# A change to a kernel

A Trainium2 kernel in Tile. Each change is traced through the code before it is run; then its result is given, and at the end why.

## The inputs

From the reference program:

~~~python
D_MODEL = 1024
BATCH = 1
SEQ = 512
DEPTH = 2
EPS = 1e-6
NEG_INF = -1e30
FORCED_SCORE = 1e9
NSA_HEADS = 8
NSA_KV_GROUPS = 2
NSA_HEAD_DIM = 64
CMP_BLOCK = 32
CMP_STRIDE = 16
CMP_HIDDEN = 256
SEL_BLOCK = 64
SEL_TOP_N = 16
WINDOW = 512
NSA_Q_BLOCK = 64
MLA_HEADS = 8
MLA_Q_RANK = 256
MLA_KV_RANK = 128
MLA_NOPE_DIM = 64
MLA_ROPE_DIM = 32
MLA_V_DIM = 64
ROPE_THETA = 10000.0
ATTN_Q_BLOCK = 128
REL_BUCKETS = 32
REL_MAX_DIST = 128
CONV_WIDTH = 3
D_FF = 2816
N_EXPERTS = 8
TOP_K = 2
D_FF_EXPERT = 1408
MOE_ROW_BLOCK = 256
NSA_Q_W = NSA_HEADS * NSA_HEAD_DIM
NSA_KV_W = NSA_KV_GROUPS * NSA_HEAD_DIM
NSA_GATE_W = NSA_HEADS * 3
EVEN_IN_SIZES = (NSA_Q_W,) + (NSA_KV_W,) * 6 + (NSA_GATE_W, MLA_Q_RANK, MLA_KV_RANK, MLA_ROPE_DIM)
EVEN_IN_W = sum(EVEN_IN_SIZES)
MIX_OUT_W = NSA_HEADS * NSA_HEAD_DIM + MLA_HEADS * MLA_V_DIM
DEPTH_2 = 1
CHUNK = 64
D_MIX = D_MODEL
LRU_WIDTH = D_MIX // 4
LRU_HEADS = 4
LRU_HEAD_DIM = LRU_WIDTH // LRU_HEADS
CONV_WIDTH_2 = 4
def setup_inputs(seed=0):
    out = dict(first_inputs(seed))
    for name, value in second_inputs(seed + 1).items():
        if name != "x":
            out[name + "_2"] = value
    return out
def setup_inputs(seed=0):
    import zlib
    import numpy as np
    out = dict(_drawn_inputs(seed))
    spreads = {}
    factors = {'nsa_q_norm': 6.854,
     'nsa_k_norm': 3.498,
     'mla_cq_norm': 3.376,
     'mla_ckv_norm': 3.224,
     'mla_q_norm': 4.216,
     'mla_k_norm': 4.639,
     'moe_b_router': 2.858,
     'norm1_g_2': 3.114,
     'lru_ba_2': 64.0,
     'lru_bx_2': 22.343,
     'lru_norm_g_2': 15.873,
     'fox_qnorm_g_2': 7.646,
     'fox_knorm_g_2': 7.891,
     'fox_norm_g_2': 14.781,
     'rwkv_w2_2': 8.0,
     'rwkv_a0_2': 5.802,
     'rwkv_kk_2': 145.45,
     'rwkv_ka_2': 6.065,
     'rwkv_ln_g_2': 33.444,
     'rwkv_ln_b_2': 35.089,
     'norm2_g_2': 3.843,
     'router_gb_2': 36.051,
     'router_eb_2': 37.465,
     'conv_b_2': 2.739}
    for name, (base, spread) in spreads.items():
        noise = np.random.default_rng([zlib.crc32(name.encode()), seed]).standard_normal(out[name].shape)
        drawn = base * np.exp(spread * noise) if base else spread * noise
        out[name] = jnp.asarray(drawn.astype(out[name].dtype))
    for name, factor in factors.items():
        out[name] = (out[name] * factor).astype(out[name].dtype)
    return out
~~~

## The kernel

This version passes the check below. Parts that the changes do not touch are left out, as marked.

~~~python
import math
from contextlib import ExitStack
import numpy as np
import concourse.bacc as bacc
import concourse.bass as bass
import concourse.tile as tile
from concourse import mybir
from concourse.bass_utils import run_bass_kernel_spmd
F32 = mybir.dt.float32
F32R = mybir.dt.float32r
BF = mybir.dt.bfloat16
I32 = mybir.dt.int32
AF = mybir.ActivationFunctionType
OP = mybir.AluOpType
# ... lines 15 to 17 left out
D = 1024
# ... lines 19 to 28 left out
class Consts:
# ... lines 30 to 32 left out
    def add(self, group, name, arr):
        arr = np.asarray(arr, np.float32)
        full = np.zeros((128, arr.shape[1]), np.float32)
        full[: arr.shape[0]] = arr
        ps = self.parts.setdefault(group, [])
        self.off[name] = (group, sum(x.shape[1] for x in ps), arr.shape[0], arr.shape[1])
        ps.append(full)
    def arrays(self):
        return {"c_" + g: np.ascontiguousarray(np.concatenate(ps, 1)) for g, ps in self.parts.items()}
def t5_bucket_np(dist):
    n = np.maximum(dist, 0)
# ... lines 44 to 51 stand in the diff
    c.add("base", "ident", np.eye(128))
    c.add("base", "ones", np.ones((128, 128)))
    c.add("base", "bones", (p[:, None] // 64 == p[None, :] // 64))
# ... lines 55 to 66 left out
    oh = np.zeros((33, 640))
    d = np.arange(640) - 127
    oh[t5_bucket_np(d), np.arange(640)] = 1
    oh[:, d < 0] = 0
    oh[32, d < 0] = NEG
    c.add("ev0", "oh", oh)
# ... lines 73 to 84 left out
    c.add("rw", "hsel16", sel.reshape(128, 384))
    c.add("b2t", "hselT16", selT.reshape(128, 1024))
    c.add("b2", "uincl", p[:, None] <= p[None, :])
    same = p[:, None] // 64 == p[None, :] // 64
    c.add("rw", "cstrict", same & (p[:, None] < p[None, :]))
    c.add("rw", "cincl", same & (p[:, None] <= p[None, :]))
# ... lines 91 to 95 left out
    c.add("rw", "lev", lev.reshape(128, 768))
    c.add("rw", "rmask", np.tile(np.arange(512) % 64 != 0, (128, 1)))
    c.add("rw", "id64", (p[:, None] % 64 == np.arange(64)[None, :]))
    c.add("moe", "ustrict", p[:, None] < p[None, :])
# ... lines 100 to 106 stand in the diff
        first = np.cumsum(caps) - caps
        c.add("moe", "shift" + n, np.tile(np.stack([shift, shift + 10000 * late, first - shift]).reshape(-1), (128, 1)))
# ... lines 109 to 114 stand in the diff
    def __init__(self, tc, A, C):
        self.tc = tc
        self.nc = tc.nc
        self.A = A
        self.C = C
        self.es = ExitStack()
        self.dbg = {}
    def pool(self, name, bufs=1, space=None, es=None, side=None):
        kw = {} if space is None else {"space": space}
        if side is not None:
            kw["side"] = side
        return (es or self.es).enter_context(self.tc.tile_pool(name=name, bufs=bufs, **kw))
# ... lines 127 to 142 left out
        src = self.A["c_" + group]
# ... lines 144 to 146 left out
    def c(self, name):
        g, o, r, n = self.C.off[name]
        return self.cts[g][:r, o:o + n]
    def mm_t(self, n=512):
        return self.mmp.tile([128, 512], F32, name="mm")
# ... lines 152 to 156 left out
        self.plan, self.wi, self.loaded, self.ready, self.limit, self.depth = plan, 0, [], [], len(plan), 3
# ... lines 158 to 177 left out
        (src, unit), raw = self.plan[i], self.loaded[i]
# ... lines 179 to 187 left out
    def widen(self, pool, n, end):
        self.more = (pool, len(self.loaded), end, n)
        self.depth = n + 3
        self.load_ahead()
# ... lines 192 to 208 left out
        mm(ps, ah, bh, start=start, stop=False)
        mm(ps, ah, bl, start=False, stop=False)
        mm(ps, al, bh, start=False, stop=stop)
    def plan_block1(self):
        A = self.A
# ... lines 214 to 231 left out
        A = self.A
# ... lines 233 to 238 left out
        A, p, num = self.A, [], self.numbers(15)
# ... lines 240 to 261 left out
    def gemm_cm(self, xh, xl, KT, tiles, consume, early=None, mid=None):
        units = []
        tiles = list(tiles if not isinstance(tiles, int) else range(tiles))
        if early:
            units = self.wnext() + self.wnext()
            pss = [self.mm_t() for _ in range(4)]
            order = list(early) + [k for k in range(KT) if k not in early]
# ... lines 269 to 298 left out
        for tb in range(4):
# ... lines 300 to 312 left out
    class Norm:
        def __init__(self, P, g, tp, outp, split=True, rb=None):
# ... lines 315 to 339 left out
        def tok(self, out):
# ... lines 341 to 346 left out
        src = self.A[name]
# ... lines 348 to 350 left out
    def ev_mix(self, plan):
        nc, tc, A = self.nc, self.tc, self.A
        with ExitStack() as es:
# ... lines 354 to 358 left out
            rtok = cv.tile([128, 4], F32, name="rtok")
            rb = cv.tile([128, 512], F32, name="nrb")
            vdram = tc.dram_tile([8, 640], F32, name="vdram")
            with ExitStack() as es2:
                xp = self.pool("ev_x", 1, es=es2)
                X = xp.tile([128, 8, 512], F32, name="X0")
# ... lines 365 to 377 left out
                oh = self.c("oh")
# ... lines 379 to 461 left out
    class Attn:
        def __init__(self, P, es, tps, lag, share, side=None):
# ... lines 464 to 496 left out
        def soft(self, score, bias, rscale, ab, qb):
# ... lines 498 to 503 left out
            p = self.pp.tile([128, 512], F32, name="P")
# ... lines 505 to 513 left out
            rs = rscale(ab, qb) if rscale else None
# ... lines 515 to 517 left out
        def turn(self, ps, abs_, qb, pts, vget, O, first, last, done):
# ... lines 519 to 534 left out
            def late():
# ... lines 536 to 543 left out
        nc, A = self.nc, self.A
# ... lines 545 to 589 left out
            tb_ = wt.tile([128, H, 16], F32, name="tb")
# ... lines 591 to 594 left out
            tb_ = wt.tile([128, H, 16], F32, name="tb")
# ... lines 596 to 598 left out
        for tb in range(4):
# ... lines 600 to 836 left out
    def proj_res(self, oh, ol, X, xres, g, tp, outp, split=True):
# ... lines 838 to 851 left out
        nc, A = self.nc, self.A
# ... lines 853 to 882 left out
    def block1_dense(self, oh, ol, dbg=None):
        nc, A = self.nc, self.A
        self.vp = self.pool("vp", 1)
        self.tp = self.pool("tp", 3)
        self.es_x = ExitStack()
        X = self.pool("xp", 1, es=self.es_x).tile([128, 8, 512], F32, name="X")
        self.X = X
# ... lines 890 to 901 left out
    def conv(self, nm, tp):
        nc, A = self.nc, self.A
        xh, xl, rb = nm.xh, nm.xl, nm.rb
        with ExitStack() as es:
# ... lines 906 to 909 left out
            keep = {}
# ... lines 911 to 947 left out
    def mix2(self, nm):
        nc, tc, A = self.nc, self.tc, self.A
        xh, xl, rb = nm.xh, nm.xl, nm.rb
        ident, ones = self.c("ident"), self.c("ones")
        tp = self.tp
        hs = (slice(0, 64), slice(64, 128))
        with ExitStack() as es:
            cv = self.pool("b2", 1, es=es)
            rtok = cv.tile([128, 4], F32, name="rtok2")
# ... lines 957 to 982 left out
                    p = tp.tile([128, 516], F32, name="pr", bufs=2)
# ... lines 984 to 992 left out
                    sq = tp.tile([128, 516], F32, name="pr", bufs=2)[:, :512]
# ... lines 994 to 1007 left out
            y, f = [tp.tile([128, 516], F32, name="pr", bufs=2)[:48, :512] for j in range(2)]
# ... lines 1009 to 1049 left out
                t = tp.tile([128, 516], F32, name="pr", bufs=2)[:48, :512]
# ... lines 1051 to 1085 left out
        ps = self.aux_t()
# ... lines 1087 to 1097 left out
        nc, A = self.nc, self.A
# ... lines 1099 to 1175 left out
        nc, A = self.nc, self.A
# ... lines 1177 to 1182 left out
    def rwkv_pre(self, j, pr, sm, V, W, out, rp):
# ... lines 1184 to 1190 left out
        cs = slice(j * 128, j * 128 + 128)
        be, kap = [rp.tile([128, 512], F32, name=n) for n in ("be", "kap")]
# ... lines 1193 to 1197 left out
        with ExitStack() as es:
            pre = self.pool("rwp", 1, es=es)
            a, kk, kn, c_, e2, sw = [pre.tile([128, 512], F32, name=n) for n in ("a_", "kk", "kn", "c_", "e2", "sw")]
            T = lambda: self.tp.tile([128, 512], F32, name="t512")
# ... lines 1202 to 1236 left out
            def tok(src):
# ... lines 1238 to 1241 left out
            p4 = tok(al)
# ... lines 1243 to 1250 left out
    def rwkv_main(self, st, sm, V, W, out, g2, bank):
# ... lines 1252 to 1257 left out
        j, be, kap, ar, wc, vtok, bhtok, khtok, RH, bon = [st[n] for n in (
            "j", "be", "kap", "ar", "wc", "vtok", "bhtok", "khtok", "RH", "bon")]
# ... lines 1260 to 1262 left out
        cs = slice(j * 128, j * 128 + 128)
        AT, X = [self.whp.tile([128, 1024], F32R, name="whi").bitcast(F32).rearrange("p (n t) -> p n t", n=8) for i in range(2)]
# ... lines 1265 to 1325 left out
        for ab in range(2):
# ... lines 1327 to 1330 left out
            p4 = ps.rearrange("p (t c) -> p t c", t=4)
# ... lines 1332 to 1347 left out
        for half in range(2):
            gps, hps = bank(), bank()
            for ab in range(2):
                for c in range(half, 8, 2):
                    tb, rs, n, co = c // 2, hs[half], ab * 4 + c // 2, slice(c * 64, c * 64 + 64)
# ... lines 1353 to 1370 left out
        ps = bank()
# ... lines 1372 to 1377 left out
        ps = bank()
        nc.tensor.matmul(ps, bones, o, start=True, stop=True)
# ... lines 1380 to 1382 left out
        ps = bank()
        nc.tensor.matmul(ps, bones, sq, start=True, stop=True)
        pg = bank()
        nc.tensor.matmul(pg, lw[:, 2, cs], sm, start=True, stop=True)
# ... lines 1387 to 1392 left out
    def proj_moe(self, oh, ol, X, g, wname, bname, gname, pool, keep=None, early=None):
        nc, tc, A = self.nc, self.tc, self.A
        n = A[wname].shape[2]
        ident, tp = self.c("ident"), self.tp
        ep = ExitStack()
        pj = self.pool("pj", 1, es=ep, side="right")
        w = pj.tile([128, 8, n], F32, name="rw")
        b = pj.tile([128, n], F32, name="rbias")
        gb = pj.tile([128, 1024], F32, name="gb")
        nc.gpsimd.dma_start(w, A[wname])
        nc.gpsimd.dma_start(b, A[bname])
        nc.gpsimd.dma_start(gb, A[gname])
# ... lines 1405 to 1410 stand in the diff
        def logits(m):
            for tb in range(4):
                nc.tensor.matmul(L_ps[:, tb * n:tb * n + n], X[:, m, tb * 128:tb * 128 + 128], w[:, m], start=m == 0 and tb == 0, stop=False,
                                 skip_group_check=True)
        def rows(m):
            ps = self.aux_t()
            for tb in range(4):
                ts = slice(tb * 128, tb * 128 + 128)
                nc.tensor.transpose(ps[:, ts], X[:, m, ts], ident)
            cs = slice(m * 128, m * 128 + 128)
            p4 = ps.rearrange("p (t c) -> p t c", t=4)
# ... lines 1422 to 1428 stand in the diff
            if m:
                logits(m - 1)
# ... lines 1431 to 1436 left out
        self.gemm_cm(oh, ol, 8, 8, consume, early)
        logits(7)
        for i, t in enumerate((acc, sq[7])):
# ... lines 1440 to 1443 left out
        rtok = pool.tile([128, 4], F32, name="rtok")
        nc.vector.tensor_scalar(y, L_ps[:, 4 * n:4 * n + 4], 1.0 / D, EPS, op0=OP.mult, op1=OP.add)
        self.rsqrt(rtok, y, pool)
        rows(7)
        L = pool.tile([128, 4, n], F32, name="L")
        for tb in range(4):
# ... lines 1450 to 1452 left out
    def top2(self, L, pool, name):
        nc = self.nc
        v8 = pool.tile([128, 4, 8], F32, name=name + "v")
        i8 = pool.tile([128, 4, 8], mybir.dt.uint32, name=name + "i")
        for tb in range(4):
            nc.vector.max(v8[:, tb], L[:, tb])
        for tb in range(4):
# ... lines 1460 to 1463 left out
        w = pool.tile([128, 2, 4], F32, name="w12")
# ... lines 1465 to 1470 left out
    def onehots(self, i8, ids, NE, pool, name):
        oh = []
        for j in range(2):
            m = pool.tile([128, 4, NE], BF, name=f"{name}{j}")
            self.nc.vector.tensor_tensor(m, ids[:, 0:NE].unsqueeze(1).broadcast_to([128, 4, NE]),
                                         i8[:, :, j:j + 1].broadcast_to([128, 4, NE]), OP.is_equal)
            oh.append(m)
        return oh
    def by_length(self, i8, NE, pool):
        nc = self.nc
        ps = self.aux_t()[:, 0:NE]
        for j, m in enumerate(self.onehots(i8, self.c("iotaE"), NE, pool, "Q")):
# ... lines 1483 to 1486 left out
        index = pool.tile([128, NE], mybir.dt.uint32, name="lindex")
        order = pool.tile([128, NE], mybir.dt.uint32, name="lorder")
        nc.vector.scalar_tensor_tensor(key, ps, -16.0, self.c("iotaE")[:, 0:NE], OP.mult, OP.add)
        if NE == 16:
            nc.vector.tensor_copy(key[:, 0:FIXED], self.c("fixed"))
        for i in range(NE // 8):
            h = slice(8 * i, 8 * i + 8)
# ... lines 1494 to 1496 left out
            nc.vector.max_index(index[:, h], v8[:, h], key)
        put = lambda o, i: nc.vector.tensor_copy(o, i)
# ... lines 1499 to 1512 stand in the diff
        for j, m in enumerate(oh):
            nc.tensor.matmul(p3[:, 0:4], self.cbf[:, 0], m, start=j == 0, stop=False, skip_group_check=True)
# ... lines 1515 to 1525 stand in the diff
        Rk = pool.tile([128, 4, NE], F32, name="Rk")
        nc.vector.tensor_tensor(Rk, p3[:, 0:4], shift[:, 1:2].broadcast_to([128, 4, NE]), OP.add)
        cf = pool.tile([128, 1], F32, name="cntf")
        ci = pool.tile([128, 1], I32, name="cnti")
        tot = pool.tile([128, NE], F32, name="tot")
        nc.vector.tensor_tensor(tot, p3[:, 4], shift[:, 0], OP.add)
# ... lines 1532 to 1544 stand in the diff
            r = pool.tile([128, 4], F32, name=f"dr{j}")
            rc = pool.tile([128, 4], F32, name=f"drc{j}")
            di = pool.tile([128, 4], I32, name=f"di{j}")
            ok = pool.tile([128, 4], F32, name=f"dok{j}")
            nc.vector.tensor_tensor(t, Rk, oh[j], OP.mult)
            nc.vector.tensor_reduce(r, t, AX.X, OP.add)
            nc.vector.tensor_tensor(t, shift[:, 2:3].broadcast_to([128, 4, NE]), oh[j], OP.mult)
            nc.vector.tensor_reduce(rc, t, AX.X, OP.add)
            nc.vector.tensor_scalar(ok, r, float(C), None, op0=OP.is_lt)
            nc.vector.scalar_tensor_tensor(rc, rc, -last, r, OP.add, OP.add)
# ... lines 1555 to 1569 stand in the diff
        cnt = nc.values_load(ci[0:1, 0:1], min_val=0, max_val=S)
        with tc.If(cnt > C), ExitStack() as es:
            p = self.pool("spill", 1, es=es)
            with tc.For_i(0, NE) as e:
                rwe = p.tile([128, 8], F32, name="rwe")
                nc.sync.dma_start(rwe, rw[bass.ds(e, 1)].rearrange("e p c -> p (e c)"))
                sel = p.tile([128, 4, NB, 128], F32, name="sel")
                WT = p.tile([128, NB, 512], F32, name="WT")
                for b in range(NB):
                    rb_ = p.tile([128, 4], F32, name="rb_")
                    nc.vector.tensor_scalar(rb_, rwe[:, 0:4], -float(C + 128 * b), None, op0=OP.add)
                    nc.vector.tensor_tensor(sel[:, :, b], self.c("iotaC")[:, 0:128].unsqueeze(1).broadcast_to([128, 4, 128]),
                                            rb_.unsqueeze(2).broadcast_to([128, 4, 128]), OP.is_equal)
                    ps = self.aux_t()
                    for tb in range(4):
                        ws = p.tile([128, 128], F32, name="ws")
                        nc.vector.tensor_scalar(ws, sel[:, tb, b], rwe[:, 4 + tb:5 + tb], None, op0=OP.mult)
                        nc.tensor.transpose(ps[:, tb * 128:tb * 128 + 128], ws, self.c("ident"))
                    nc.vector.tensor_copy(WT[:, b], ps)
                xe = p.tile([128, 8, NB * 128], F32, name="xe")
                for tb in range(4):
                    xn = p.tile([128, 1024], F32, name="xn")
                    nc.sync.dma_start(xn, xs[tb * 128:tb * 128 + 128])
                    nc.vector.tensor_scalar(xn, xn, rtok[:, tb:tb + 1], None, op0=OP.mult)
                    for k in range(8):
                        ps = self.mm_t()[:, :NB * 128]
                        nc.tensor.matmul(ps, xn[:, k * 128:k * 128 + 128], sel[:, tb].rearrange("p b s -> p (b s)"), start=True, stop=True)
                        if tb == 0:
                            nc.vector.tensor_copy(xe[:, k], ps)
                        else:
                            nc.vector.tensor_tensor(xe[:, k], xe[:, k], ps, OP.add)
                expert(p, e, xe, WT, NB)
    class Slots:
        def __init__(self, P, Rp, rtok, caps, NL, pool, tmp):
            self.P, self.Rp, self.NE, self.caps, self.NL, self.pool, self.tmp = P, Rp, len(caps), caps, NL, pool, tmp
            self.nb = nb = (max(caps) + 127) // 128
            NE = self.NE
            self.vals = pool.tile([128, 4, 5], BF, name="vals")
            P.nc.vector.tensor_copy(self.vals[:, :, 0:2], P.c("tok").rearrange("p (t c) -> p t c", t=4))
            self.parts([self.vals[:, :, 2 + q:3 + q] for q in range(3)], rtok.unsqueeze(2), "r")
            self.ii = pool.tile([128, nb * NE], I32, name="idx")
# ... lines 1611 to 1619 stand in the diff
                nc.vector.tensor_copy(o, d)
                if q < 2:
                    r = self.pool.tile([128, 4, d.shape[2]], F32, name=f"vrest{name}{q}")
                    nc.vector.tensor_tensor(r, d, o, OP.subtract)
                    d = r
        def weights(self, We):
            self.wv = self.pool.tile([128, 3, 4, self.NE], BF, name="wvals")
            self.parts([self.wv[:, q] for q in range(3)], We, "w")
        def pending(self):
            for e, sel in self.sels:
                ps = self.P.aux_t()
                bl = self.blocks(e, ps, 3)
# ... lines 1632 to 1637 stand in the diff
        def products(self, sel, bl, e, cs):
            nc = self.P.nc
            for j, n, o in bl:
                for tb in range(4):
                    v = self.vals[:, tb] if e is None else self.wv[:, :, tb, e]
                    nc.tensor.matmul(o[:n, cs], sel[:, tb, j * 128:j * 128 + n], v, start=tb == 0, stop=tb == 3, skip_group_check=True)
# ... lines 1644 to 1649 stand in the diff
                return
            C = self.caps[e]
            sel = self.tmp.tile([128, 4, C], BF, name="sel")
            nc.vector.tensor_tensor(sel, P.c("iotaC")[:, 0:C].unsqueeze(1).broadcast_to([128, 4, C]),
                                    self.Rp[:, :, e].unsqueeze(2).broadcast_to([128, 4, C]), OP.is_equal)
            bl = self.blocks(e, P.aux_t(), 8)
            self.products(sel, bl, None, slice(0, 5))
            if self.wv is not None:
                self.products(sel, bl, e, slice(5, 8))
            else:
                self.sels.append((e, sel))
            q = e - self.NE + self.NL
            for j, n, o in bl:
                with nc.allow_low_precision("whole numbers"):
                    self.total(self.ii, j, n, e, o[:, 0:2])
# ... lines 1665 to 1670 stand in the diff
                        for tb in range(4):
                            nc.tensor.matmul(o[n:2 * n, 0:2], sel[:, tb, j * 128:j * 128 + n], self.vals[:, tb, 0:2],
                                             start=tb == 0, stop=tb == 3, skip_group_check=True)
                        nc.vector.tensor_reduce(self.idf[n:2 * n, j, q:q + 1], o[n:2 * n, 0:2], AX.X, OP.add)
    def results(self, name, n, pool):
        Y = self.tc.dram_tile([n + 1, D], F32, name=name)
        z = pool.tile([16, 64], F32, name="zrow")
        self.nc.gpsimd.memset(z, 0.0)
        self.nc.gpsimd.dma_start(Y[n:n + 1].rearrange("a (p c) -> (a p) c", p=16), z)
        return Y
    def moe_consts(self, pool):
        self.consts("moe", pool)
# ... lines 1683 to 1685 left out
    def gather(self, out, src, idx, n, add=False):
        kw = dict(compute_op=OP.add) if add else {}
        self.nc.gpsimd.indirect_dma_start(**kw, out=out, out_offset=None, in_=src,
                                          in_offset=bass.IndirectOffsetOnAxis(ap=idx[:n, :1], axis=0))
    def moe1(self, oh, ol, X, g, g_next, keep=None):
        nc, tc, A, tp, vp = self.nc, self.tc, self.A, self.tp, self.vp
        C, NE, caps = 160, 8, CAPS["1"]
        ident = self.c("ident")
        with ExitStack() as es:
            mp = self.pool("m1", 1, es=es)
            self.moe_consts(mp)
            xs, rtok, L = self.proj_moe(oh, ol, X, g, "moe_rw", "moe_rb", "moe_grow", mp)
            self.es_xhl.close()
            R = C - 128
            rows, xes = {}, {}
            esw = ExitStack()
            tx = self.pool("m1x", 2, es=esw)
            def fetch(e):
                if e < NE:
                    rows[e] = []
                    for j, n in ((0, 128), (1, R))[:1 + (caps[e] > 128)]:
                        r = tx.tile([128, 1024], F32, name=f"xg{j}")
                        self.gather(r[:n], xs, sl.ii[:, j * NE + e:j * NE + e + 1], n)
                        rows[e].append(r)
            v8, i8 = self.top2(L, mp, "e")
            self.order = order = self.by_length(i8, NE, mp)
            self.depth = 2
            self.load_ahead()
            ohs = self.onehots(i8, order, NE, mp, "M")
            Rk, Rp, ci = self.ranks(ohs, "1", mp)
            sl = self.Slots(self, Rp, rtok, caps, 1, mp, tx)
# ... lines 1717 to 1723 stand in the diff
                e = nc.values_load(order[0:1, bass.ds(e, 1)], engines=[mybir.EngineType.SP], min_val=0, max_val=7,
                                   skip_runtime_bounds_check_because="a position among 8 values")
                for b in range(NB):
                    xb = slice(b * 128, b * 128 + 128)
                    hT = p.tile([128, 11, 128], F32, name="hT")
                    for blk in range(3):
                        n = 512 if blk < 2 else 384
                        g, u = self.mm_t(), self.mm_t()
                        for i in range(4):
                            w = p.tile([128, 2048], F32, name="wsp")
                            nc.sync.dma_start(w, A["moe_gu"][bass.ds(e, 1), blk * 4 + i].rearrange("e p c -> p (e c)"))
                            for q in range(2):
                                k, c = 2 * i + q, q * 2 * n
                                nc.tensor.matmul(g[:, :n], xe[:, k, xb], w[:, c:c + n], start=k == 0, stop=k == 7)
                                nc.tensor.matmul(u[:, :n], xe[:, k, xb], w[:, c + n:c + 2 * n], start=k == 0, stop=k == 7)
# ... lines 1739 to 1763 left out
            tw = self.pool("m1w", 2, es=esw)
            Y = self.results("Y1", sum(caps[:-1]), mp)
# ... lines 1766 to 1788 left out
                    xes[e] = tw.tile([128, 8, 256], F32R, name="xe"), tw.tile([128, 8, R], F32, name="xr") if caps[e] > 128 else None
# ... lines 1790 to 1853 left out
            for e in range(NE):
                xe = xes.pop(e)
# ... lines 1856 to 1858 left out
                for b in range(3):
                    n = 512 if b < 2 else 384
                    ab, rem = [self.mm_t(), self.mm_t()], self.acc_t() if more else None
                    for i in range(4):
# ... lines 1863 to 1872 left out
                        if e == NE - 1:
                            if b + i == 0:
                                OH = [mp.tile([128, 512], F32R, name=f"OH{j}") for j in range(1 + more)]
                                for j, d in enumerate(OH):
                                    nc.gpsimd.tensor_scalar(d, self.c("iotaT"), sl.idf[:, j, 0:1], None, op0=OP.is_equal)
# ... lines 1878 to 1891 left out
                if e < NE - 1:
                    yt = tw.tile([128, 1024], F32, name="yt")
# ... lines 1894 to 1906 left out
            yp = [tw2.tile([128, 1024], F32R, name=f"yp{j}") for j in range(3 if more else 2)]
            for i in range(2):
                c = slice(i * 512, i * 512 + 512)
                for j, (src, n) in enumerate(srcs):
                    w = sl.ws[:n, j * NE + NE - 1:j * NE + NE]
                    hi, lo = (yp[0][:, c], yp[1][:, c]) if j == 0 else (yp[2][:n, c], yp[2][n:2 * n, c])
                    nc.scalar.activation(hi, src[i][:n], AF.Copy, scale=w)
                    nc.vector.scalar_tensor_tensor(lo, src[i][:n], w, hi.bitcast(F32), OP.mult, OP.subtract)
            sums = [(yp[0], OH[0]), (yp[1], OH[0])] + ([(yp[2][:2 * R], OH[1][:2 * R])] if more else [])
            self.open_xhl()
            nm = self.Norm(self, g_next, tp, vp)
            for m in range(8):
                c = slice(m * 128, m * 128 + 128)
                ps = self.mm_t()
                for j, (y, o) in enumerate(sums):
# ... lines 1922 to 1924 left out
                if keep is not None:
                    nc.sync.dma_start(keep[:, m], X[:, m])
# ... lines 1927 to 1941 stand in the diff
            tx = self.pool("m2x", 3, es=es, side="right")
            def fetch(e):
                if e < NE:
                    rows[e] = tx.tile([128, 1024], F32, name="xg0")
                    self.gather(rows[e][:caps[e]], xs, sl.ii[:, e:e + 1], caps[e])
            gv, gi = self.top2(L[:, :, 0:8], mp, "g")
            ne = mp.tile([128, 4, 16], F32, name="ne")
            nc.vector.tensor_tensor(ne, self.c("iotaG").unsqueeze(1).broadcast_to([128, 4, 16]), gi[:, :, 0:1].broadcast_to([128, 4, 16]),
# ... lines 1950 to 1962 stand in the diff
            nc.vector.tensor_tensor(pe, L[:, :, 0:4], gv[:, :, 0:1].broadcast_to([128, 4, 4]), OP.subtract)
            nc.scalar.activation(pe, pe, AF.Exp)
            nc.vector.tensor_reduce(gp, pe, AX.X, OP.add)
# ... lines 1966 to 1972 stand in the diff
                                   skip_runtime_bounds_check_because="a position among 16 values")
                wd = p.tile([128, 2, 1024], F32, name="wd")
                nc.sync.dma_start(wd.rearrange("p k c -> p (k c)"), A["moe2_dn"][bass.ds(e, 1)].rearrange("e p c -> p (e c)"))
# ... lines 1976 to 1986 stand in the diff
                    ps = self.aux_t()
                    for j in range(2):
# ... lines 1989 to 1992 left out
                    for nh in range(2):
                        yp = self.mm_t()
                        for j in range(2):
# ... lines 1996 to 2010 stand in the diff
                    return
                if hf == 0:
                    xes[e] = [tw.tile([128, 8, 128], F32R, name=n) for n in ("xeh", "xel")]
                n = caps[e]
# ... lines 2015 to 2020 left out
            def up(e, hf, gu):
                xh, xl = [t[:, :, :caps[e]] for t in xes[e]]
                units = self.wnext()
                for j in range(4):
                    k = hf * 4 + j
                    hi, lo = units[j // 2]
                    c = slice((j % 2) * 512, (j % 2) * 512 + 512)
                    self.mm3(gu[:caps[e]], xh[:, k], xl[:, k], hi[:, c], lo[:, c], k == 0, k == 7)
            def act(e, gu):
                n = caps[e]
                h = tw.tile([128, 256], F32, name="h")[:n]
                f = sl.rs[:n, e:e + 1]
                nc.scalar.activation(h, gu[:n, 0:256], AF.Silu, scale=f)
                nc.vector.scalar_tensor_tensor(h, gu[:n, 256:512], f, h, OP.mult, OP.mult)
                return h
            def down(e, h):
                n = caps[e]
# ... lines 2038 to 2040 left out
                hh, hl = [tw.tile([128, 2, 128], F32R, name=name)[:, :, :n] for name in ("hh", "hl")]
                self.split(hh, hl, ps[:, 0:2 * n].rearrange("p (k c) -> p k c", c=n))
# ... lines 2043 to 2073 stand in the diff
            for e in range(NE + 1):
                if e < NE:
                    gu = self.mm_t()
                    up(e, 0, gu)
                if e == 0:
                    sl.pending()
                sl.step(e + 3)
# ... lines 2081 to 2084 left out
                if e < NE:
                    up(e, 1, gu)
                    h = act(e, gu)
# ... lines 2088 to 2106 stand in the diff
        oh, ol = self.ev_mix(self.plan_block1() + self.plan_moe1() + self.plan_mix2() + self.plan_out2() + self.plan_moe2())
        zh, zl = self.block1_dense(oh, ol)
        X, vp = self.X, self.vp
        xd = self.tc.dram_tile([128, 8, 512], F32, name="xkeep")
# ... lines 2111 to 2114 left out
        X = self.pool("xp2", 1, es=self.es_x, side="right").tile([128, 8, 512], F32, name="X")
# ... lines 2116 to 2124 left out
def per_part(v):
    return np.ascontiguousarray(v.reshape(-1, 128).T)
# ... lines 2127 to 2130 left out
def prepare(I):
    I = {k: np.asarray(v) for k, v in I.items()}
# ... lines 2133 to 2164 left out
    gu = np.stack([wg.reshape(8, 128, 22, 128), wu.reshape(8, 128, 22, 128)], 3)
# ... lines 2166 to 2177 left out
    gu = np.zeros((8, 12, 128, 2048), np.float32)
# ... lines 2179 to 2195 left out
    def put(n, a):
        vec[:, B2VEC[n][0]:B2VEC[n][1]] = a
# ... lines 2198 to 2200 left out
    for n, src in (("lcb", "conv_b_2"), ("lba", "lru_ba_2"), ("lbx", "lru_bx_2"), ("lam", "lru_lambda_2"), ("lng", "lru_norm_g_2"),
                   ("fng", "fox_norm_g_2"), ("w0", "rwkv_w0_2"), ("a0", "rwkv_a0_2"), ("kk", "rwkv_kk_2"), ("ka", "rwkv_ka_2"),
                   ("rk", "rwkv_rk_2"), ("lng2", "rwkv_ln_g_2"), ("lnb", "rwkv_ln_b_2")):
# ... lines 2204 to 2220 left out
    gu = np.concatenate([I["exp_w_gate_2"][0], I["exp_w_up_2"][0]], 2)
# ... lines 2222 to 2224 left out
def kernel(**inputs):
    nc = bacc.Bacc("TRN2", target_bir_lowering=False, num_devices=1)
    C = make_consts()
    feed = prepare(inputs)
    feed.update(C.arrays())
    arrays, A = {}, {}
# ... lines 2231 to 2233 left out
        A[name] = nc.dram_tensor(f"in_{name}_dram", a.shape, mybir.dt.from_np(a.dtype), kind="ExternalInput").ap()
# ... lines 2235 to 2239 left out
~~~

## The check

Each version is built for the chip and then run in the instruction-level simulator with its race detector on. The run must end, and the outputs must be finite and agree with the reference within bounds. A version can fail by a data race, a semaphore race, a deadlock, NaN or inf, wrong values, a read of memory that it has not written, or a refusal by the build. The simulator fills memory that was never written with NaN and refuses most reads of bytes that still belong to an earlier tile. Tile gives a tile its slot at its first write; tiles of one tag take their slots in the order in which the code first writes them, while other ready work may be reordered; a deadlock over slots is found when the kernel is built. The race detector takes semaphore waits and drains, with what follows from them, as order. Queue order serves between TensorE's matmuls and transposes, except in the row-tile case below; on another engine it does not order a compute instruction's write after an earlier compute instruction's read, whatever the distance. It also counts as data races, when nothing orders them, two engines on one PSUM bank and 32-partition quadrant, reads included; two matmuls from different row tiles of one tiling mode into one bank and quadrant; and two Pool instructions in which different Q7 cores both read or both write the same 16 partitions, the cores being counted from each operand's start partition. A wait on an engine's compute instruction covers its earlier compute instructions. Most reads of SBUF or PSUM bytes last written under another tensor's name are refused, padding included.

## Change 1, to the kernel above

~~~diff
--- before.py
+++ after.py
@@ -44,8 +44,8 @@
     nf = np.maximum(n, 16).astype(np.float32)
     large = 16 + (np.log(nf / np.float32(16)) / np.float32(math.log(128 / 16)) * np.float32(16)).astype(np.int32)
     return np.where(n < 16, n, np.minimum(large, 31))
-CAPS = {"1": [128, 160] * 3 + [160] * 2, "2": [128] * 3 + [128, 96, 64] * 3 + [96] * 2 + [64] * 2}
-FIXED = 3
+CAPS = {"1": [128, 160] * 3 + [160] * 2, "2": [128] * 4 + [128, 96, 64] * 3 + [96, 96, 64]}
+FIXED = 4
 def make_consts():
     c = Consts()
     p = np.arange(128)
@@ -100,7 +100,7 @@
     c.add("moe", "iotaE", np.tile(np.arange(16), (128, 1)))
     c.add("moe", "iotaG", np.tile(np.arange(16) // 4, (128, 1)))
     c.add("moe", "iotaC", np.tile(np.arange(160) - 10000, (128, 1)))
-    for n, NL in (("1", 1), ("2", 2)):
+    for n, NL in (("1", 1), ("2", 0)):
         caps = np.array(CAPS[n])
         late = np.arange(len(caps)) >= len(caps) - NL
         shift = caps.max() - caps
@@ -109,6 +109,7 @@
     c.add("moe", "fixed", np.tile(10000 - np.arange(FIXED), (128, 1)))
     c.add("moe", "iotaT", np.tile(np.arange(512), (128, 1)))
     tok = p[:, None] + 128 * np.arange(4)[None, :]
+    c.add("moe", "token", tok)
     c.add("moe", "tok", np.stack([tok // 256 * 256, tok % 256], 2).reshape(128, 8))
     return c
 class Prog:
@@ -1405,6 +1406,7 @@
         nc.vector.tensor_tensor(w, w, g.unsqueeze(2).broadcast_to([128, 8, n]), OP.mult)
         xs = tc.dram_tile([S, D], F32, name="xs_" + gname)
         xd = xs.rearrange("(t p) d -> p t d", p=128)
+        kd = None if keep is None else keep.rearrange("(t p) d -> p t d", p=128)
         acc = pj.tile([128, 512], F32, name="nacc")
         L_ps = self.acc_t()
         sq = {}
@@ -1422,7 +1424,9 @@
             r = tp.tile([128, 512], F32, name="t512").rearrange("p (t c) -> p t c", t=4)
             nc.vector.tensor_tensor(r, p4, gb[:, cs].unsqueeze(1).broadcast_to([128, 4, 128]), OP.mult)
             if keep is not None:
-                nc.scalar.activation(keep[:, :, cs], p4, AF.Copy)
+                x = pj.tile([128, 512], F32, name="xrow", bufs=2).rearrange("p (t c) -> p t c", t=4)
+                nc.scalar.activation(x, p4, AF.Copy)
+                nc.scalar.dma_start(kd[:, :, cs], x)
             nc.gpsimd.dma_start(xd[:, :, cs], r)
         def consume(m, ps):
             nc.vector.tensor_tensor(X[:, m], X[:, m], ps, OP.add)
@@ -1499,14 +1503,13 @@
         if NE == 8:
             put(order.rearrange("p (a b) -> p b a", b=2), index.rearrange("p (b a) -> p b a", b=2))
         else:
-            o = order[:, 3:12].rearrange("p (a b) -> p b a", b=3)
-            put(order[:, 0:3], index[:, 0:3])
-            put(o[:, 0:2], index[:, 8:14].rearrange("p (b a) -> p b a", b=2))
-            put(o[:, 2], index[:, 5:8])
-            put(order[:, 12:14], index[:, 14:16])
-            put(order[:, 14:16], index[:, 3:5])
+            o = order[:, 4:16].rearrange("p (a b) -> p b a", b=3)
+            put(order[:, 0:4], index[:, 0:4])
+            put(o[:, 0:2, 0:3], index[:, 8:14].rearrange("p (b a) -> p b a", b=2))
+            put(o[:, 0:2, 3], index[:, 14:16])
+            put(o[:, 2], index[:, 4:8])
         return order
-    def ranks(self, oh, which, pool):
+    def ranks(self, oh, which, pool, others=False):
         nc, NE = self.nc, oh[0].shape[2]
         ps = self.aux_t()
         p3 = ps[:, :5 * NE].rearrange("p (t e) -> p t e", e=NE)
@@ -1515,11 +1518,15 @@
             for tb in range(4):
                 nc.tensor.matmul(p3[:, tb + 1:5], self.cbf[:, 1], m[:, tb:tb + 1].broadcast_to([128, 4 - tb, NE]), start=False,
                                  stop=j == 1 and tb == 3, skip_group_check=True)
-        n = "" if which else "3"
-        M = pool.tile([128, 4, NE], F32, name="M" + n)
-        Rp = pool.tile([128, 4, NE], F32, name="Rp" + n)
+        M, Rp, T = [pool.tile([128, 4, NE], F32, name=n + (which or "f")) for n in ("M", "Rp", "T")]
         nc.vector.tensor_tensor(M, oh[0], oh[1], OP.add)
-        nc.vector.scalar_tensor_tensor(Rp, M, -10000.0, p3[:, 0:4], OP.mult, OP.add)
+        if others:
+            nc.vector.tensor_tensor(T, p3[:, 4:5].broadcast_to([128, 4, NE]), self.c("token").unsqueeze(2).broadcast_to([128, 4, NE]), OP.add)
+            nc.vector.scalar_tensor_tensor(T, p3[:, 0:4], -2.0, T, OP.mult, OP.add)
+            nc.vector.scalar_tensor_tensor(T, M, 0.0, T, OP.is_equal, OP.mult)
+            nc.vector.scalar_tensor_tensor(Rp, p3[:, 0:4], -10000.0, T, OP.add, OP.add)
+        else:
+            nc.vector.scalar_tensor_tensor(Rp, M, -10000.0, p3[:, 0:4], OP.mult, OP.add)
         if not which:
             return Rp
         shift = self.c("shift" + which).rearrange("p (a e) -> p a e", a=3)
@@ -1532,13 +1539,24 @@
         nc.vector.tensor_reduce(cf, tot, AX.X, OP.max)
         nc.vector.tensor_copy(ci, cf)
         return Rk, Rp, ci
-    def route(self, oh, Rk, Rp, w12, which, NL, pool):
+    def by_expert(self, oh, Rp, w12, which, pool):
+        nc, NE = self.nc, len(CAPS[which])
+        shift = self.c("shift" + which).rearrange("p (a e) -> p a e", a=3)
+        We, W2 = [pool.tile([128, 4, NE], F32, name=n) for n in ("We", "We2")]
+        for j, t in enumerate((We, W2)):
+            nc.vector.tensor_tensor(t, oh[j], w12[:, j].unsqueeze(2).broadcast_to([128, 4, NE]), OP.mult)
+        nc.vector.tensor_tensor(We, We, W2, OP.add)
+        rw = self.tc.dram_tile([NE, 128, 8], F32, name=f"rw{NE}")
+        rws = pool.tile([128, NE, 8], F32, name="rws")
+        nc.gpsimd.tensor_tensor(rws[:, :, 0:4], Rp.rearrange("p t e -> p e t"), shift[:, 0].unsqueeze(2).broadcast_to([128, NE, 4]), OP.add)
+        nc.gpsimd.tensor_copy(rws[:, :, 4:8], We.rearrange("p t e -> p e t"))
+        nc.gpsimd.dma_start(rw.rearrange("e p c -> p e c"), rws)
+        return rw, We
+    def route(self, oh, Rk, which, NL, pool):
         nc, caps = self.nc, CAPS[which]
         NE, C = len(caps), max(caps)
         shift = self.c("shift" + which).rearrange("p (a e) -> p a e", a=3)
         dest = []
-        ohw = []
-        We = pool.tile([128, 4, NE], F32, name="We")
         last = float(sum(caps[:NE - NL]))
         for j in range(2):
             t = pool.tile([128, 4, NE], F32, name=f"dt{j}")
@@ -1555,15 +1573,7 @@
             nc.vector.tensor_tensor(rc, rc, ok, OP.mult)
             nc.vector.tensor_scalar(di, rc, last, None, op0=OP.add)
             dest.append(di)
-            nc.vector.tensor_tensor(t, oh[j], w12[:, j].unsqueeze(2).broadcast_to([128, 4, NE]), OP.mult)
-            ohw.append(t)
-        nc.vector.tensor_tensor(We, ohw[0], ohw[1], OP.add)
-        rw = self.tc.dram_tile([NE, 128, 8], F32, name=f"rw{NE}")
-        rws = pool.tile([128, NE, 8], F32, name="rws")
-        nc.gpsimd.tensor_tensor(rws[:, :, 0:4], Rp.rearrange("p t e -> p e t"), shift[:, 0].unsqueeze(2).broadcast_to([128, NE, 4]), OP.add)
-        nc.gpsimd.tensor_copy(rws[:, :, 4:8], We.rearrange("p t e -> p e t"))
-        nc.gpsimd.dma_start(rw.rearrange("e p c -> p e c"), rws)
-        return dest, rw, We
+        return dest
     def spill(self, xs, rtok, rw, ci, NE, C, expert):
         nc, tc = self.nc, self.tc
         NB = (S - C + 127) // 128
@@ -1611,9 +1621,12 @@
             self.rs = pool.tile([128, nb * NE], F32, name="rslot")
             self.ws = pool.tile([128, nb * NE], F32, name="wslot")
             self.warm = pool.tile([128, 1], F32, name="warm")
-            self.wv, self.sels = None, []
-            self.idf = pool.tile([128, nb, NL], F32, name="idf")
-            P.nc.gpsimd.memset(self.idf, 0.0)
+            self.wv, self.sels, self.members = None, [], False
+            if NL:
+                self.idf = pool.tile([128, nb, NL], F32, name="idf")
+                P.nc.gpsimd.memset(self.idf, 0.0)
+            else:
+                self.members = True
         def parts(self, outs, d, name):
             nc = self.P.nc
             for q, o in enumerate(outs):
@@ -1632,6 +1645,7 @@
                 self.products(sel, bl, e, slice(0, 3))
                 for j, n, o in bl:
                     self.total(self.ws, j, n, e, o)
+                    self.listed(j, n, e)
         def blocks(self, e, ps, w):
             c = self.caps[e]
             return [(j, min(128, c - j * 128), ps[:, j * w:j * w + w]) for j in range((c + 127) // 128)]
@@ -1644,6 +1658,10 @@
         def total(self, out, j, n, e, o):
             c = j * self.NE + e
             self.P.nc.vector.tensor_reduce(out[:n, c:c + 1], o[:n], AX.X, OP.add)
+        def listed(self, j, n, e):
+            if self.members:
+                c = slice(j * self.NE + e, j * self.NE + e + 1)
+                self.P.nc.vector.scalar_tensor_tensor(self.rs[:n, c], self.ws[:n, c], 0.0, self.rs[:n, c], OP.not_equal, OP.mult)
         def step(self, e):
             P, nc = self.P, self.P.nc
             if e >= self.NE:
@@ -1665,6 +1683,7 @@
                 self.total(self.rs, j, n, e, o[:, 2:5])
                 if self.wv is not None:
                     self.total(self.ws, j, n, e, o[:, 5:8])
+                    self.listed(j, n, e)
                 if q >= 0:
                     nc.vector.tensor_reduce(self.idf[:n, j, q:q + 1], o[:n, 0:2], AX.X, OP.add)
                     if n <= 64:
@@ -1717,7 +1736,8 @@
             sl.step(0)
             fetch(0)
             w12 = self.weights(v8, mp)
-            dest, rw, We = self.route(ohs, Rk, Rp, w12, "1", 1, mp)
+            dest = self.route(ohs, Rk, "1", 1, mp)
+            rw, We = self.by_expert(ohs, Rp, w12, "1", mp)
             sl.weights(We)
             self.split_next()
             def expert(p, e, xe, WT, NB):
@@ -1927,15 +1947,13 @@
         return nm
     def moe2(self, oh, ol, X, g, out):
         nc, tc, A = self.nc, self.tc, self.A
-        C, NE, NL, caps = 128, 16, 2, CAPS["2"]
-        row0 = np.cumsum([0] + caps).tolist()
+        C, NE, caps = 128, 16, CAPS["2"]
         ident = self.c("ident")
         with ExitStack() as es:
             mp = self.pool("m2", 1, es=es)
             self.moe_consts(mp)
-            xt = mp.tile([128, 4, 1024], F32, name="xt")
-            self.widen(self.pool("raw2", 5, es=es), 5, len(self.plan))
-            xs, rtok, L = self.proj_moe(oh, ol, X, g, "moe2_rw", "moe2_rb", "moe2_grow", mp, keep=xt, early=(0, 1, 6, 7))
+            self.widen(self.pool("raw2", 8, es=es), 8, len(self.plan))
+            xs, rtok, L = self.proj_moe(oh, ol, X, g, "moe2_rw", "moe2_rb", "moe2_grow", mp, keep=out, early=(0, 1, 6, 7))
             self.es_x.close()
             self.es_xhl.close()
             rows, xes = {}, {}
@@ -1950,13 +1968,13 @@
                                     OP.not_equal)
             nc.vector.scalar_tensor_tensor(ne, ne, -3.0e38, L[:, :, 8:24], OP.mult, OP.add)
             v8, i8 = self.top2(ne, mp, "e")
-            sl = self.Slots(self, self.ranks(self.onehots(i8, self.c("iotaE"), FIXED, mp, "F"), None, mp), rtok, caps, NL, mp, tx)
-            for e in range(FIXED):
+            sl = self.Slots(self, self.ranks(self.onehots(i8, self.c("iotaE"), FIXED, mp, "F"), None, mp, True), rtok, caps, 0, mp, tx)
+            for e in range(3):
                 sl.step(e)
                 fetch(e)
             self.order = order = self.by_length(i8, NE, mp)
             ohs = self.onehots(i8, order, NE, mp, "M")
-            Rk, Rp, ci = self.ranks(ohs, "2", mp)
+            _, Rp, ci = self.ranks(ohs, "2", mp, True)
             sl.Rp = Rp
             pe = mp.tile([128, 4, 4], F32, name="pe")
             gp = mp.tile([128, 4], F32, name="gp")
@@ -1966,7 +1984,7 @@
             nc.vector.reciprocal(gp, gp)
             w12 = self.weights(v8, mp)
             nc.vector.tensor_tensor(w12, w12, gp.unsqueeze(1).broadcast_to([128, 2, 4]), OP.mult)
-            dest, rw, We = self.route(ohs, Rk, Rp, w12, "2", NL, mp)
+            rw, We = self.by_expert(ohs, Rp, w12, "2", mp)
             sl.weights(We)
             def expert(p, e, xe, WT, NB):
                 e = nc.values_load(order[0:1, bass.ds(e, 1)], engines=[mybir.EngineType.SP], min_val=0, max_val=15,
@@ -1976,11 +1994,12 @@
                 for b in range(NB):
                     gu = self.mm_t()
                     for hf in range(2):
-                        w = p.tile([128, 4, 512], F32, name="w")
-                        nc.sync.dma_start(w.rearrange("p k c -> p (k c)"), A["moe2_gu"][bass.ds(e, 1), hf].rearrange("e p c -> p (e c)"))
+                        src = A["moe2_gu"][bass.ds(e, 1), hf].rearrange("e p c -> p (e c)")
                         for j in range(4):
+                            w = p.tile([128, 512], F32, name="w")
+                            nc.sync.dma_start(w, src[:, j * 512:j * 512 + 512])
                             k = hf * 4 + j
-                            nc.tensor.matmul(gu, xe[:, k, b * 128:b * 128 + 128], w[:, j], start=k == 0, stop=k == 7)
+                            nc.tensor.matmul(gu, xe[:, k, b * 128:b * 128 + 128], w, start=k == 0, stop=k == 7)
                     h = p.tile([128, 256], F32, name="hs")
                     nc.scalar.activation(h, gu[:, 0:256], AF.Silu)
                     nc.vector.tensor_tensor(h, gu[:, 256:512], h, OP.mult)
@@ -1996,15 +2015,17 @@
                             nc.tensor.matmul(yp, hT[:, j * 128:j * 128 + 128], wd[:, j, nh * 512:nh * 512 + 512], start=j == 0, stop=j == 1)
                         nc.vector.tensor_copy(y[:, nh * 512:nh * 512 + 512], yp)
                     for tb in range(4):
+                        o = p.tile([128, 1024], F32, name="o")
+                        nc.sync.dma_start(o, out[tb * 128:tb * 128 + 128])
                         for nh in range(2):
                             ps = self.mm_t()
                             nc.tensor.matmul(ps, WT[:, b, tb * 128:tb * 128 + 128], y[:, nh * 512:nh * 512 + 512], start=True, stop=True)
-                            x = xt[:, tb, nh * 512:nh * 512 + 512]
+                            x = o[:, nh * 512:nh * 512 + 512]
                             nc.vector.tensor_tensor(x, x, ps, OP.add)
+                        nc.sync.dma_start(out[tb * 128:tb * 128 + 128], o)
             self.spill(xs, rtok, rw, ci, NE, C, expert)
             nc.scalar.activation(sl.warm, sl.wv[:, 2, 0, 0:1], AF.Silu)
             tw = self.pool("m2w", 2, es=es, side="right")
-            Y = self.results("Y2", row0[NE - NL], mp)
             self.load_ahead()
             def flip(e, hf):
                 if e >= NE:
@@ -2043,31 +2064,17 @@
                 return hh, hl
             def down2(e, hh, hl):
                 units = self.wnext()
-                n, late = caps[e], e - NE + NL
-                if late >= 0:
-                    yp = tw.tile([128, 1024], F32R, name="yp", bufs=NL)
-                    OH = tw.tile([128, 512], F32R, name="OH", bufs=NL)
-                    nc.gpsimd.tensor_scalar(OH, self.c("iotaT"), sl.idf[:, 0, late:late + 1], None, op0=OP.is_equal)
-                    lates.append((OH, yp))
-                else:
-                    yt = tw.tile([128, 1024], F32, name="yt")
-                w = sl.ws[:n, e:e + 1]
+                n = caps[e]
+                yt = tw.tile([128, 1024], F32, name="yt")[:n]
                 for nh in range(2):
                     y = self.mm_t()[:n]
                     c = slice(nh * 512, nh * 512 + 512)
                     for j in range(2):
                         hi, lo = units[j]
                         self.mm3(y, hh[:, j], hl[:, j], hi[:, c], lo[:, c], j == 0, j == 1)
-                    if late >= 0:
-                        nc.scalar.activation(yp[:n, c], y, AF.Copy, scale=w)
-                        nc.vector.scalar_tensor_tensor(yp[n:2 * n, c], y, w, yp[:n, c].bitcast(F32), OP.mult, OP.subtract)
-                    elif nh == 0:
-                        nc.scalar.activation(yt[:n, c], y, AF.Copy, scale=w)
-                    else:
-                        nc.vector.tensor_scalar(yt[:n, c], y, w, None, op0=OP.mult)
-                if late < 0:
-                    nc.gpsimd.dma_start(Y[row0[e]:row0[e] + n], yt[:n])
-            lates = []
+                    nc.scalar.activation(yt[:, c], y, AF.Copy, scale=sl.ws[:n, e:e + 1])
+                nc.gpsimd.indirect_dma_start(out=out, out_offset=bass.IndirectOffsetOnAxis(ap=sl.ii[:n, e:e + 1], axis=0),
+                                             in_=yt, in_offset=None, compute_op=OP.add)
             for hf in range(2):
                 flip(0, hf)
             h = None
@@ -2088,19 +2095,6 @@
                 flip(e + 1, 1)
                 if e:
                     down2(e - 1, *hs_)
-                if e == NE - NL:
-                    for j in range(2):
-                        for tb in range(4):
-                            self.gather(xt[:, tb], Y, dest[j][:, tb:tb + 1], 128, True)
-            for tb in range(4):
-                o = tx.tile([128, 1024], F32, name="xg0")
-                for nh in range(2):
-                    c = slice(nh * 512, nh * 512 + 512)
-                    ps = self.mm_t()
-                    for i, (OH, yp) in enumerate(lates):
-                        nc.tensor.matmul(ps, OH[:, tb * 128:tb * 128 + 128], yp[:, c], start=i == 0, stop=i == NL - 1)
-                    nc.vector.tensor_tensor(o[:, c], xt[:, tb, c], ps, OP.add)
-                nc.sync.dma_start(out[tb * 128:tb * 128 + 128], o)
     def whole(self, out):
         A = self.A
         self.setup()
~~~

### Trace

1. The hunks in the diff's order, a line each.
   - `CAPS["2"]`, `FIXED`: 16 capacities in a new order, fixed experts 3 to 4.
   - `make_consts`: `NL` is 0 for "2"; a new constant `token`, [128,4], joins group `moe`.
   - `proj_moe`: `keep` becomes a DRAM view `kd`; a new tile `xrow` (bufs=2 in `pj`) and a DMA on the Activation queue.
   - `by_length`: new index slices into `order`.
   - `ranks`: parameter `others`; tiles named `n + (which or "f")` for n in M, Rp, T; new arithmetic.
   - `route` split: `by_expert` holds `We`, `We2`, `rw`, `rws`; `route` keeps only `dest`.
   - `Slots`: `idf` only if `NL`; `members`; `listed` scales `rs`.
   - `moe1`: calls `route`, then `by_expert`.
   - `moe2`: no `xt`, `Y2`, `dest` or `lates`; pool `raw2` has 8 buffers; the spill reads and rewrites `out`; `down2` does an accumulating scatter into `out`.

2. `CAPS["2"]` is 4 + 9 + 3 = 16 entries. Positions 4 to 12 are 128, 96, 64 three times; 13 and 14 are 96, 15 is 64. In `by_length`, `order[:, 4:16]` with b=3 gives shape [p, 3, 4]. `o[:, 0, 0:3]` covers positions 4, 7, 10 (cap 128) and takes index 8 to 10. `o[:, 1, 0:3]` covers 5, 8, 11 (cap 96) and takes 11 to 13. `o[:, 0:2, 3]` covers 13 and 14 (both 96) and takes 14 and 15. `o[:, 2]` covers 6, 9, 12, 15 (all 64) and takes 4 to 7. Every position is written once and every index is used once. The sort lines are left out; the old code also gave the large capacities to index 8 onwards and the 64s to the indices just after the fixed ones.

3. `NL` = 0 in `make_consts`: `late` compares with `>= 16`, so all entries are False, and the shape of `shift2` stays three rows of NE. `route` is no longer called for "2", so row 2 of the shift is not needed there. `token` is in the group `moe`, which `moe_consts` loads before `self.c("token")` is read.

4. Arithmetic of `ranks` with `others`. `p3[:, 0:4]` is the count r of earlier members and `p3[:, 4]` is the total N. `T` = N + token − 2r, masked to zero where M is not 0; `Rp` = r − 10000 + T. A member gets r − 10000, a non-member N + token − r − 10000. With N = 100: members fill slots 0 to 99, and the first non-member, for instance token 0 with r = 0, gets slot 100. All slots below the capacity then name different tokens. This fits the `iotaC` range, which starts at −10000. The values stay below 2^24, so fp32 is exact. The operands take one PSUM input per instruction: `p3[:, 4:5]` with `token` in SBUF, and `p3[:, 0:4]` with `T`. This is legal for the Vector engine.

5. Tile names in `ranks`. Does any new name meet an existing tag of the same pool? The new line is `M, Rp, T = [pool.tile([128, 4, NE], F32, name=n + (which or "f")) for n in ("M", "Rp", "T")]`. The calls give:
   - `None`: `Mf`, `Rpf`, `Tf`.
   - `"2"`: `M2`, `Rp2`, `T2`.
   - `"1"`: `M1`, `Rp1`, `T1`.

   The one-hot tiles are named `name=f"{name}{j}"` with j = 0, 1. `moe1` has `ohs = self.onehots(ohs...)` in the form `self.onehots(i8, order, NE, mp, "M")`, so its tiles are `M0` and `M1`. The next line is `Rk, Rp, ci = self.ranks(ohs, "1", mp)`, with the same `mp`. So `M1` names two tiles in one pool: the BF [128,4,8] one-hot of the second choice and the F32 [128,4,8] sum. Before the change the sum was `"M" + n` with n empty, that is `M`, which met neither.

6. What sharing that tag means. `mp = self.pool("m1", 1, es=es)` has bufs=1, and neither `tile` call passes its own `bufs` or `tag`. Tiles of one name share slots in this code: `name="pr", bufs=2` is used for several tiles that rotate through two slots, and `mm_t` rotates through `name="mm"`. So tag `M1` has one slot, sized to the larger tile.
   - The first write of one-hot `M1` is the `is_equal` instruction of `onehots` at j = 1; it takes the slot.
   - The matmuls on `m` for j = 1 read it.
   - Then `nc.vector.tensor_tensor(M, oh[0], oh[1], OP.add)` is the first write of the sum `M1`, and it reads `oh[1]`, the one-hot `M1`.

   The sum's slot becomes free only when the one-hot tile is released, and the release depends on all its accessors. This instruction is one of those accessors. It therefore waits for a release that waits for it.

7. Could the one-hot be released earlier by some other route? No. Later readers exist as well: `route` reads `oh[j]` in `nc.vector.tensor_tensor(t, Rk, oh[j], OP.mult)` and `by_expert` reads `oh[j]` for `W2`. Even without these, the add alone closes the cycle. No reordering helps, because the one-hot must be written before the add reads it. The cycle is over slots, which the build finds.

8. Does the same happen in `moe2`? There `mp` holds `M0`, `M1` beside `Mf` and `M2`, and `F0`, `F1` from the fixed one-hots. No pair meets. `Q0`, `Q1` in `by_length` meet nothing either. The fault is in `moe1` only, but `moe1` is part of the same kernel and is always traced.

9. Remaining places, briefly. `listed` runs after `total(self.ws, ...)` in both callers and after `rs` is written, so `rs` and `ws` have writers. `idf` is skipped only with `NL` = 0, where q = e − 16 is at most −1, so `if q >= 0` is never taken. The scatter in `down2` adds into `out`: the Trainium skill's DMA page says repeated indices in one scatter lose addends, and step 4 gives distinct tokens per expert. Successive scatters touch the same rows and need an earlier one's completion; both write `out` under its own name, which is a dependence Tile tracks. The accumulate is issued from GpSimd, where that page requires it.

10. Space: `xt` freed 16 KiB a partition, while `raw2` gained three buffers and `xrow` added 4 KiB. The size of a `raw2` buffer is in left-out lines, so the total cannot be formed; it is not used for the verdict.

11. Weighing. The arithmetic, index slices and scatter hold on the printed lines. The collision of the name `M1` in pool `m1` with one buffer is certain on every schedule: the add needs the slot that its own operand occupies. The forecast is a deadlock over slots, met while the kernel is built.

Verdict before the run: it deadlocks (chance of passing: 3 in 100).

### Result

The version deadlocked.

~~~text
DeadlockException: Deadlock detected!
Tile pr_12976 (needed by I-12977, InstMemset from kernel.py::985) is waiting for a slot of tag 'pr' (without tag= or offset=, a tile's tag is its name) of pool 'tp' (bufs=2); all of that tag's slots are held by pr_12906, pr_12936.
Tile M1_7252 (needed by I-7255, InstTensorTensor from kernel.py::1522) is waiting for a slot of tag 'M1' (without tag= or offset=, a tile's tag is its name) of pool 'm1' (bufs=1); all of that tag's slots are held by M1_7239.
If the tiles on a line above must be live at the same time, raise bufs= for their tag or give some of them another tag.
  line 2230, in kernel: with tile.TileContext(nc) as tc:
~~~

## Trying a fix

Steps 5 to 7 found it: `M1_7239` is the second one-hot of `moe1`, and `M1_7252` is the sum that I-7255 writes at line 1522 in `ranks`. The `pr` line, memset I-12977 at 985, likely reports later work held up behind it.

~~~diff
--- before.py
+++ after.py
@@ -1519,5 +1519,5 @@
                 nc.tensor.matmul(p3[:, tb + 1:5], self.cbf[:, 1], m[:, tb:tb + 1].broadcast_to([128, 4 - tb, NE]), start=False,
                                  stop=j == 1 and tb == 3, skip_group_check=True)
-        M, Rp, T = [pool.tile([128, 4, NE], F32, name=n + (which or "f")) for n in ("M", "Rp", "T")]
+        M, Rp, T = [pool.tile([128, 4, NE], F32, name=n + (which or "f")) for n in ("Ms", "Rp", "T")]
         nc.vector.tensor_tensor(M, oh[0], oh[1], OP.add)
         if others:
~~~

The sums become `Ms1`, `Msf` and `Ms2`, which meet no printed name, so the add no longer needs its operand's slot. In `m1` the split tag costs at most 128 bytes a partition. The main risk is a fault that the deadlock hid in `moe2`: the order of the scatters into `out`. The `pr` wait should go with its cause. Chance of passing: 77 in 100.

The patched version passed the check.

The pass confirms that a name of its own for the sum cures the deadlock, and it bears out the guess that the `pr` stall was a consequence, since its lines are unchanged. The feared fault, the order of the scatters, did not show in the check, though the patched version was not run on a chip. The patch adds no order and gives up no part of the change.

## Why change 1 failed

The rule comes from the message: without a tag or offset argument a tile's tag is its name, and tiles of one tag share the pool's slots. With one slot, an instruction that first writes the later tile cannot also read the earlier one, because the slot is released only after all accessors of its holder, that instruction included. Before the change the sum in `moe1` was named `M`, which met no one-hot.

On a chip. The build stops while the instructions are being ordered, so no program exists and nothing reaches a chip.

The trace in hindsight. Steps 5 to 7 decided it, and the message confirms them.

Step 5 is false in one quotation, "`ohs = self.onehots(ohs...)`": the code has `ohs = self.onehots(i8, order, NE, mp, "M")`, and the names drawn from it, `M0` and `M1`, are right. Step 1 leaves out that the 16 capacities are not only reordered: one 64 also becomes a 128, so there are seven of 128 and four of 64, against six and five before.

Step 4 rests on `cbf`, whose filling is left out, step 2 partly on unseen sort lines, and step 9 on Tile ordering the scatters. The pass of the patched version settles these doubts, and the space total of step 10, as far as the check goes. The trace names the `pr` tag only as an example in step 6 and does not foresee its stall.

To carry over. When a change builds tile names from a prefix and a suffix, write out the resulting strings for every call and compare them with every other tile name or tag in the same pool, written out or generated. A match on a tag with one slot deadlocks when the later tile's first write reads the earlier tile, or when some other use of the earlier tile must wait for that write.
